# A change to a kernel

A Trainium2 kernel in raw Bass. Each change is traced through the code before it is run; then its result is given, and at the end why.

## The inputs

From the reference program:

~~~python
D_MODEL = 1024
BATCH = 1
SEQ = 1024
DEPTH = 1
DEC_BATCH = 8
DEC_SEQ = 1
PAST_LEN = 1024
PAGE_SIZE = 128
HEAD_DIM = 64
N_HEADS = 8
N_KV_HEADS = 2
GQA_GROUP = N_HEADS // N_KV_HEADS
WINDOW = 128
D_ATTN = N_HEADS * HEAD_DIM
D_KV = N_KV_HEADS * HEAD_DIM
D_LRU = 256
N_LRU_BLOCKS = 4
LRU_BLOCK = D_LRU // N_LRU_BLOCKS
LRU_CONV = 4
LRU_C = 8.0
D_SC = 256
SC_CONV = 3
D_MIX = D_ATTN + D_LRU + D_SC
D_IN = D_ATTN + 2 * D_KV + 2 * D_LRU + 3 * D_SC
D_FF = 2816
FFN_CONV = 3
EPS = 1e-6
kernel_name = "hymba_style_swa_rglru_shortconv_decoder_step"
_drawn_inputs = setup_inputs
def setup_inputs(seed: int = 0) -> dict:
    key = jax.random.key(seed)
    ks = jax.random.split(key, 32)
    nrm = jax.random.normal
    f32 = jnp.float32
    win = min(WINDOW, PAST_LEN)
    u = jax.random.uniform(ks[20], (DEPTH, D_LRU), f32, 0.9, 0.999)
    s = u ** (1.0 / LRU_C)
    lam = jnp.log(s) - jnp.log1p(-s)
    return {
        "x_prompt": nrm(ks[0], (BATCH, SEQ, D_MODEL), f32),
        "x_sample": nrm(ks[1], (DEC_BATCH, DEC_SEQ, D_MODEL), f32),
        "cache_k": nrm(ks[2], (DEPTH, DEC_BATCH, win, N_KV_HEADS, HEAD_DIM), f32),
        "cache_v": nrm(ks[3], (DEPTH, DEC_BATCH, win, N_KV_HEADS, HEAD_DIM), f32),
        "state_rglru": 0.5 * nrm(ks[4], (DEPTH, DEC_BATCH, D_LRU), f32),
        "state_lru_conv": 0.5 * nrm(ks[5], (DEPTH, DEC_BATCH, LRU_CONV - 1, D_LRU), f32),
        "state_sconv": 0.5 * nrm(ks[6], (DEPTH, DEC_BATCH, SC_CONV - 1, D_SC), f32),
        "state_ffn_conv": 0.5 * nrm(ks[7], (DEPTH, DEC_BATCH, FFN_CONV - 1, 2 * D_FF), f32),
        "g_mix": 1.0 + 0.02 * nrm(ks[8], (DEPTH, D_MODEL), f32),
        "w_in": nrm(ks[9], (DEPTH, D_MODEL, D_IN), f32) * D_MODEL ** -0.5,
        "sinks": 0.5 * nrm(ks[10], (DEPTH, N_HEADS), f32),
        "lru_conv_w": nrm(ks[11], (DEPTH, LRU_CONV, D_LRU), f32) * LRU_CONV ** -0.5,
        "lru_conv_b": 0.01 * nrm(ks[12], (DEPTH, D_LRU), f32),
        "lru_wa": nrm(ks[13], (DEPTH, N_LRU_BLOCKS, LRU_BLOCK, LRU_BLOCK), f32) * LRU_BLOCK ** -0.5,
        "lru_ba": 0.01 * nrm(ks[14], (DEPTH, D_LRU), f32),
        "lru_wi": nrm(ks[15], (DEPTH, N_LRU_BLOCKS, LRU_BLOCK, LRU_BLOCK), f32) * LRU_BLOCK ** -0.5,
        "lru_bi": 0.01 * nrm(ks[16], (DEPTH, D_LRU), f32),
        "lru_lambda": lam,
        "sc_conv_w": nrm(ks[17], (DEPTH, SC_CONV, D_SC), f32) * SC_CONV ** -0.5,
        "g_out": 1.0 + 0.02 * nrm(ks[18], (DEPTH, D_MIX), f32),
        "w_out": nrm(ks[19], (DEPTH, D_MIX, D_MODEL), f32) * D_MIX ** -0.5,
        "g_ffn": 1.0 + 0.02 * nrm(ks[21], (DEPTH, D_MODEL), f32),
        "w_up": nrm(ks[22], (DEPTH, D_MODEL, 2 * D_FF), f32) * D_MODEL ** -0.5,
        "ffn_conv_w": nrm(ks[23], (DEPTH, FFN_CONV, 2 * D_FF), f32) * FFN_CONV ** -0.5,
        "w_down": nrm(ks[24], (DEPTH, D_FF, D_MODEL), f32) * D_FF ** -0.5,
        "g_final": 1.0 + 0.02 * nrm(ks[25], (D_MODEL,), f32),
    }
def setup_inputs(seed=0):
    import zlib
    import numpy as np
    out = dict(_drawn_inputs(seed))
    spreads = {}
    factors = {'sinks': 8.0,
     'lru_ba': 8.0,
     'lru_bi': 8.0,
     'g_out': 29.919,
     'g_final': 21.907,
     'g_ffn': 7.19}
    for name, (base, spread) in spreads.items():
        noise = np.random.default_rng([zlib.crc32(name.encode()), seed]).standard_normal(out[name].shape)
        drawn = base * np.exp(spread * noise) if base else spread * noise
        out[name] = __import__('jax').numpy.asarray(drawn.astype(out[name].dtype))
    for name, factor in factors.items():
        out[name] = (out[name] * factor).astype(out[name].dtype)
    return out
~~~

## The kernel

This version passes the check below. Parts that the changes do not touch are left out, as marked.

~~~python
from contextlib import ExitStack
import numpy as np
import concourse.bass as bass
from concourse import mybir
F32 = mybir.dt.float32
F32R = mybir.dt.float32r
ALU = mybir.AluOpType
ACT = mybir.ActivationFunctionType
P = 128
D = 1024
KD = D // P
SEQ = 1024
NS = 8
T = SEQ + NS
NT = 3
TW = T // NT
# ... lines 17 to 22 left out
FF = 2816
NF = FF // P
NG = NF // 2
# ... lines 26 to 29 left out
RAW, SPLIT = 3, 2
# ... lines 31 to 37 left out
T_PAIRS = (range(0, 4), range(4, 6), range(6, 8), range(8, 12))
S_UNITS = (range(0, 4), range(4, 8), range(8, 12), range(0))
# ... lines 40 to 42 left out
HALF = KD // 2
# ... lines 44 to 61 left out
    after, order = {}, []
# ... lines 63 to 137 left out
UP_ORDER = ("p1", "g1", "p6", "p2", "g2", "p7", "p5", "u1", "p4", "u2", "p3")
X_PARTS = ("b11", "b21", "b12", "b22", "D2", "D3", "t2a", "t2b", "D4", "D1")
# ... lines 140 to 143 left out
def product_at(n, name):
    if n == 0:
        return FIRST_ORDER.index(name) + 1
    return len(FIRST_ORDER) + len(UP_ORDER) * (n - 1) + UP_ORDER.index(name) + 1
# ... lines 148 to 156 left out
    return max(product_at(n, p) for p, (part, _, _, _) in PRODUCTS.items() if part == name)
# ... lines 158 to 178 left out
def s_output(u, p):
    m1, m2 = 2 * (u % 4), 2 * (u % 4) + 1
    return {"p2": (m1, 0), "p6": (m1, 1), "p3": (m1, 1), "p5": (m2, 1), "p7": (m2, 1), "p4": (m2, 0)}[p]
LOADS = phases(lambda tp: [("T", tp, c) for c in range(2)], lambda u: [("S", u, c) for c in range(2)])
LOAD_AT = numbered(LOADS)
SPLITS = phases(lambda tp: [("T", tp, c) for c in range(2)], lambda u: [("S", u, p) for p in S_PARTS])
SPLIT_N = numbered(SPLITS)
DONE_N = numbered(phases(lambda tp: [("T", tp, e) for e in ("c0", "m0", "m1")], lambda u: [("S", u, p) for p in S_ORDER]))
READ_N = numbered(phases(lambda tp: [("T", tp, i) for i in range(2)], lambda u: [("S", u, p) for p in S_READS]))
N_SLOTS = DOWN_SLOT0 + len(LOADS)
def x_items(g, names):
    return [(g, name, i) for name in names for i in range(2)]
# ... lines 191 to 196 stand in the diff
        return (S_PARTS.index(x),)
    e = (2 * t_place(n)[1] + x) % 4
    return 2 * e, 2 * e + 1
def split_used(split):
# ... lines 201 to 203 left out
    return DONE_N["S", n, next(p for p in S_ORDER if PRODUCTS[p][0] == x)]
# ... lines 205 to 255 left out
        self.eng, self.sem, self.n = eng, sem, 0
# ... lines 257 to 260 left out
def build(nc, dram, outs):
    ctx = ExitStack()
    with ctx:
        def sb(name, shape, dt=F32):
            return ctx.enter_context(nc.sbuf_tensor(name, shape, dt))
        def sem(name):
            return ctx.enter_context(nc.semaphore(name))
        x_sb = sb("x_sb", [P, KD, T])
# ... lines 269 to 286 left out
        rstd = zb[:, 10, :]
        zb_flat = zb[:, :, :].rearrange("p k t -> p (k t)")
        att = sb("att", [P, 9 * TW])
# ... lines 290 to 320 left out
        eps = sb("eps", [P, 1])
        small = sb("small", [P, 64])
# ... lines 323 to 353 left out
        PADC = SEQ + 2 + 3 * NS
# ... lines 355 to 368 left out
        pair_buf = scratch(2 * T)
        pad_u = sb("pad_u", [P, PADC])[:, :]
        raw_view = [r[:, :] for r in raw] + [att[:, 3 * TW:3 * TW + KD * P]]
        v1, v2, v3 = (att[:, o * TW:(o + 1) * TW] for o in range(3))
        act_f = [att[:, 6 * TW:9 * TW], pair_buf[:, 0:T]]
# ... lines 374 to 380 stand in the diff
        last_sq = [att[:, o:o + TW] for o in (0, TW, 2 * TW, 6 * TW)]
        x2_d = nc.dram_tensor("x2_d", [P, KD, T], F32)
        part_hi = {p: split_hi[e // 2][:, (e % 2) * HALF * P:(e % 2 + 1) * HALF * P] for e, p in enumerate(PART_HOME)}
        part_lo = {p: split_lo[e // 2][:, (e % 2) * HALF * P:(e % 2 + 1) * HALF * P] for e, p in enumerate(PART_HOME)}
        low, high = slice(0, HALF), slice(HALF, KD)
        t0, t1, t2 = (slice(t * TW, (t + 1) * TW) for t in range(NT))
        x_made = {"b11": (low, t0), "b21": (high, t0), "b12": (low, t1), "b22": (high, t1), "t2a": (low, t2), "t2b": (high, t2),
                  "D1": (low, t0), "D2": (high, t1), "D3": (low, t1), "D4": (high, t0)}
        x_home = {"b11": (low, t0), "b21": (high, t0), "b22": (high, t1), "b12": (low, t1), "D1": (low, t1), "t2a": (low, t2), "t2b": (high, t2)}
        x_hi = {p: h_hi[:, k, t] for p, (k, t) in x_home.items()} | {
            f"D{d + 2}": hx_hi[:, d * HALF:(d + 1) * HALF, :] for d in range(3)}
# ... lines 392 to 423 left out
        x2_back = [sem(f"x2_back{m}") for m in range(HALF)]
        x2_last_back = sem("x2_last_back")
        x_part_made, x_hi_ready, x_ready = sem("x_part_made"), sem("x_hi_ready"), sem("x_ready")
        part_sum_ready, part_hi_ready, part_lo_ready = sem("part_sum_ready"), sem("part_hi_ready"), sem("part_lo_ready")
        product_done, read_by_act, read_by_dve = sem("product_done"), sem("read_by_act"), sem("read_by_dve")
        carried, state_out, tap_done, conv_done = sem("carried"), sem("state_out"), sem("tap_done"), sem("conv_done")
# ... lines 430 to 441 left out
        trans_done, probs_t_ready = sem("trans_done"), sem("probs_t_ready")
        s_ready, s_neg_ready, s_exp_done = sem("s_ready"), sem("s_neg_ready"), sem("s_exp_done")
        xc_ready, decay_ready, bx_ready, root_done, gelu_done = sem("xc_ready"), sem("decay_ready"), sem("bx_ready"), sem("root_done"), sem("gelu_done")
# ... lines 445 to 451 stand in the diff
        fin_sq_ready, fin_added, last_sq_ready, last_added, fin_sum_done, fin_root_done = sem("fin_sq_ready"), sem("fin_added"), sem("last_sq_ready"), sem("last_added"), sem("fin_sum_done"), sem("fin_root_done")
        fin_gain_done, fin_rstd_ready, y_ready, y_mid_ready, y_last_ready = sem("fin_gain_done"), sem("fin_rstd_ready"), sem("y_ready"), sem("y_mid_ready"), sem("y_last_ready")
        stage_ready, stored, kv_stored = sem("stage_ready"), sem("stored"), sem("kv_stored")
        def tile(t):
            return slice(t * TW, (t + 1) * TW)
# ... lines 457 to 463 left out
        def unit_block(u, part):
            return down_raw("S", u, int(part[2]) - 1)[:, :, int(part[1]) - 1, :]
        def unit_home(homes, u, part):
            h = S_PARTS.index(part)
            return homes[h // 2][:, (h % 2) * HALF * P:(h % 2) * HALF * P + chunks_of("S", u) * P]
        def unit_sum(u, part):
            return down_sum[SUMS.index(part)][:, 0:chunks_of("S", u) * P]
        def by_chunk(ap):
            return ap.rearrange("p (k c) -> p k c", c=P)
        def item_chunks(item):
            g, _, i = item
# ... lines 475 to 481 stand in the diff
            return (2 * t_place(tp)[1] + c) % 4
        def f32(ap):
            return ap.bitcast(F32)
        block = ctx.enter_context(nc.Block())
        @block.sync
        def _(sp):
            w_dram = dram["w"]
            def load_slot(s):
                u, q = s - FFN_SLOT0, s - DOWN_SLOT0
                if RAW <= s < FFN_SLOT0 + RAW:
                    before = s - RAW
                    sp.wait_ge(w_hi_ready, split_at(before))
                    sp.wait_ge(w_lo_ready, split_at(before))
# ... lines 495 to 499 left out
            def load_down(q):
                kind, n, c = LOADS[q]
                if q < 4:
                    sp.wait_ge(part_lo_ready, parts_by((2 * NF + q) // 2 - 2))
                else:
                    old, o, oc = LOADS[q - 4]
                    sp.wait_ge(down_lo, SPLIT_N[(old, o, oc) if old == "T" else ("S", o, ("a11", "a22")[oc])])
                mp, g = n % 4, group_of(n)
                cols = slice(c * HALF * P + mp % 2 * 2 * P, c * HALF * P + mp % 2 * 2 * P + 2 * P)
                k, first = GROUP_PAIRS[g], down_block(GROUP_PAIR0[g], mp // 2)
                whole = k if g < 2 else k - 1
                to = raw_view[raw_of(DOWN_SLOT0 + q)][:, 0:2 * k * P].rearrange("p (k c) -> p k c", k=k)
                landed = raw_landed[raw_of(DOWN_SLOT0 + q)]
                sp.dma_start(to[:, 0:whole, :], w_dram[first:first + 6 * whole - 5:6, :, cols].rearrange("k p c -> p k c")).then_inc(landed, 16)
                if whole < k:
                    sp.dma_start(to[:, whole, :], w_dram[down_block(NG - 1, mp // 2)][:, cols]).then_inc(landed, 16)
            def store_pair(j):
                sp.wait_ge(pair_ready, j + 1)
                sp.dma_start(act_d[j, 0], act_f[0]).then_inc(act_stored, 16)
                sp.dma_start(act_d[j, 1:3].rearrange("r p t -> p r t"), pair_buf.rearrange("p (r t) -> p r t", r=2)).then_inc(act_stored, 16)
            def load_item(n):
                item = X_ITEMS[n]
# ... lines 522 to 536 stand in the diff
                    n = slice(p * KD * P // 2, (p + 1) * KD * P // 2)
                    sp.dma_start(raw[0][:, n], w_dram[Z_BLOCK[0]][:, n]).then_inc((w0_landed, raw_landed[0])[p], 16)
                sp.dma_start(x_sb[:, k, tile(0)], dram["x"][:, k, tile(0)]).then_inc(x0_landed[p], 16)
            load_slot(1)
            for t in range(1, NT):
                sp.dma_start(x_sb[:, :, tile(t)], dram["x"][:, :, tile(t)]).then_inc(x_landed[t], 16)
# ... lines 543 to 563 left out
            for s in range(OUT_SLOT0, FFN_SLOT0 + RAW + 1):
                load_slot(s)
                if s == OUT_SLOT0 + 2:
                    sp.wait_ge(scratch_free, 1)
                    for m in range(FREE_EARLY[0]):
                        sp.dma_start(x_sb[:, m, :], dram["x"][:, m, :]).then_inc(x_back[m], 16)
                if s == OUT_SLOT0 + 3:
                    sp.wait_ge(task_done, done_at(("norm", "A", 1)))
                    for m in range(*FREE_EARLY):
                        sp.dma_start(x_sb[:, m, :], dram["x"][:, m, :]).then_inc(x_back[m], 16)
                    sp.wait_ge(job_read, OUT_JOB0)
                if OUT_SLOT0 + 4 <= s < OUT_SLOT0 + 4 + KD - FREE_EARLY[1]:
                    m = FREE_EARLY[1] + s - OUT_SLOT0 - 4
                    sp.dma_start(x_sb[:, m, :], dram["x"][:, m, :]).then_inc(x_back[m], 16)
# ... lines 578 to 581 left out
            for n in range(2, NF + 2):
                for h in range(2):
                    if n < NF:
                        load_slot(FFN_SLOT0 + 2 * n + h)
                    else:
# ... lines 587 to 620 stand in the diff
                    n += 1
            assert n == len(X_ITEMS)
            sp.dma_start(outs["ffn_tail"], ffn_tail[:, :]).then_inc(stored, 16)
            sp.dma_start(outs["ffn_sample"], ffn_st[:, :]).then_inc(stored, 16)
            for n in range(4 * NT):
                t, m = (1, 0, 2)[n // 4], slice(n % 4 * 2, n % 4 * 2 + 2)
                if n < 4 + FIN_POOL // 2:
                    sp.wait_ge(y_ready, n + 1)
                elif n < 8:
# ... lines 630 to 632 left out
                sp.dma_start(outs["y"][:, m, tile(t)], x_sb[:, m, tile(t)]).then_inc(stored, 16)
            for t in range(NT):
                sp.wait_ge(x2_stored[t], 16 * HALF)
            for m in range(HALF):
                sp.wait_ge(x2_back[m], 16)
            sp.wait_ge(x2_last_back, 16)
            sp.wait_ge(act_stored, 32 * NG)
# ... lines 640 to 642 left out
        def _(pool):
            link = Link(pool, p_link)
            nc.gpsimd.memset(ones[:, :], 1.0).then_inc(consts_made, 1)
            nc.gpsimd.memset(eps[:, :], EPS).then_inc(consts_made, 1)
# ... lines 647 to 671 left out
            pool.wait_ge(x_ready, len(X_PARTS))
            nc.gpsimd.memset(pad_g[:, 0:2], 0.0)
            nc.gpsimd.memset(pad_u[:, 0:2], 0.0)
            for n in range(NF):
                for c, pad in ((0, pad_g), (1, pad_u)):
                    if n:
                        pool.wait_ge(conv_done, 2 * (n - 1) + (2, 1)[c])
                        pool.wait_ge(state_out, 2 * (n - 1) + c + 1)
                    st = ffn_st[:, 16 * (2 * n + c):16 * (2 * n + c + 1)].rearrange("p (b k) -> p b k", b=NS)
                    nc.gpsimd.tensor_copy(samples(pad)[:, :, 0:2], st).then_inc(carried, 1)
                for c, pad in ((0, pad_g), (1, pad_u)):
# ... lines 683 to 686 left out
                    nc.gpsimd.tensor_copy(st, samples(pad)[:, :, 1:3]).then_inc(state_out, 1)
            pool.wait_ge(fin_gain_done, 4 * len(S_UNITS[2]))
# ... lines 689 to 695 left out
        def _(act):
            link = Link(act, a_link)
            def hi(s):
                act.wait_ge(raw_landed[raw_of(s)], landed_at(s))
                before = split_before(s)
                if before is not None:
                    act.wait_ge(job_done, last_job(before) + 1)
# ... lines 703 to 715 left out
            for t in range(NT):
# ... lines 717 to 728 left out
                if t == 1:
                    nc.scalar.activation(sq_x[0], x_sb[:, :, tile(0)], ACT.Square).then_inc(sq_ready, 1)
                    hi(2)
            root(("norm", "x", 0), rstd[:, tile(0)], D)
            for t in range(1, NT):
                nc.scalar.activation(sq_x[t], x_sb[:, :, tile(t)], ACT.Square).then_inc(sq_ready, 1)
# ... lines 735 to 750 left out
            def lru_sqrt(c):
                act.wait_ge(bx_ready, c + 1)
                nc.scalar.activation(conv_t[:, 0:T], conv_t[:, 0:T], ACT.Sqrt).then_inc(root_done, 1)
# ... lines 754 to 816 left out
            def x2_square(j):
# ... lines 818 to 824 left out
                nc.scalar.activation(x2_sq[i % 2] if i else x2_sum[t], x_sb[:, m, tile(t)], ACT.Square).then_inc(x2_sq_ready, 1)
                if i % 2:
                    ms = slice(m // 2 * 2, m // 2 * 2 + 2)
                    act.dma_start(x2_d[:, ms, tile(t)], x_sb[:, ms, tile(t)]).then_inc(x2_stored[t], 16)
            def x_part_hi(name):
# ... lines 830 to 834 left out
                elif name == "D1":
                    act.wait_ge(product_done, product_at(0, "c22"))
# ... lines 837 to 839 left out
            def part(n, name):
                if n == 0 or n == 1 and name in SUMS:
                    act.wait_ge(job_done, last_job(split_before(FFN_SLOT0 + PART_HOME.index(name) // 2)) + 1)
                else:
                    act.wait_ge(product_done, part_used(n - 1, name))
# ... lines 845 to 917 left out
            def read_v1(n):
                act.wait_ge(product_done, product_at(n, "p1"))
# ... lines 920 to 922 left out
            def read_c11(n):
                act.wait_ge(product_done, product_at(n, "p2"))
                act.wait_ge(conv_done, 2 * n)
                nc.scalar.activation(pad_g[:, 2:2 + TW], bank["A"], ACT.Copy).then_inc(read_by_act, 1)
            def read_first(name):
                act.wait_ge(product_done, product_at(0, name))
                if name in ("c11", "c12"):
                    act.wait_ge(x_ready, len(X_PARTS))
                pad, t = (pad_g, pad_u)[name[1] == "2"], int(name[2]) - 1
                nc.scalar.activation(pad[:, 2 + t * TW:2 + (t + 1) * TW], bank[FIRST_PRODUCTS[name][2]], ACT.Copy).then_inc(read_by_act, 1)
            def read_rest(n, c):
                act.wait_ge(product_done, product_at(n, ("g2", "u2")[c]))
                if n:
                    act.wait_ge(conv_done, 2 * (n - 1) + (2, 1)[c])
                    act.wait_ge(state_out, 2 * (n - 1) + c + 1)
# ... lines 938 to 940 left out
            def tap(n, c):
# ... lines 942 to 945 left out
                if n:
                    act.wait_ge(conv_done, 2 * (n - 1) + (2, 1)[c])
# ... lines 948 to 950 left out
            def silu(n):
                act.wait_ge(conv_done, 2 * n + 2)
                nc.scalar.activation(y_g, y_g, ACT.Silu).then_inc(silu_done, 1)
            def t_hi(tp, c):
                e, s = t_entry(tp, c), down_slot("T", tp, c)
                act.wait_ge(raw_landed[raw_of(s)], landed_at(s))
                if tp < 2:
                    act.wait_ge(product_done, max(part_used(NF - 1, p) for p in PART_HOME[2 * e:2 * e + 2]))
                else:
                    act.wait_ge(down_done, HOME_FREE["T", tp, c])
                n = 2 * chunks_of("T", tp) * P
                nc.scalar.activation(split_hi[e][:, 0:n], raw_view[raw_of(s)][:, 0:n], ACT.Copy).then_inc(down_hi, 1)
            def s_hi(u, part):
                act.wait_ge(down_done, HOME_FREE["S", u, part])
# ... lines 965 to 968 left out
                else:
                    s = down_slot("S", u, int(part[2]) - 1)
                    act.wait_ge(raw_landed[raw_of(s)], landed_at(s))
                    nc.scalar.activation(by_chunk(unit_home(split_hi, u, part)), unit_block(u, part), ACT.Copy).then_inc(down_hi, 1)
# ... lines 973 to 981 stand in the diff
                    act.wait_ge(down_done, DONE_N["S", 4 * g - 1, S_ORDER[S_X.index(name)]])
                nc.scalar.activation(item_home(y_hi, item), item_stage(item), ACT.Copy).then_inc(act_hi_ready, 1)
            def preload(u):
                a, b, _ = S_BANKS[u % 2]
                act.wait_ge(down_done, DONE_N["S", u, "p1"])
                act.wait_ge(down_read, BANK_FREE["S", u, 1])
                nc.scalar.activation(down_ps[b], down_ps[a], ACT.Copy, scale=-1.0).then_inc(preloaded, 1)
            def mid_square(u, p):
                m, t = s_output(u, p)
                k = square_n(u, p)
                act.wait_ge(down_read, READ_N["S", u, p])
# ... lines 993 to 998 left out
                nc.scalar.activation(dst, x_sb[:, m, tile(t)], ACT.Square).then_inc(fin_sq_ready, 1)
                act.wait_ge(fin_sq_ready, k + 1)
                nc.scalar.activation(x_sb[:, m, tile(t)], x_sb[:, m, tile(t)], ACT.Copy, scale=gain_fin[:, m:m + 1]).then_inc(fin_gain_done, 1)
# ... lines 1002 to 1017 left out
            for n in range(1, NF):
                more = n < NF - 1
# ... lines 1020 to 1034 left out
                if more:
                    for name in ("a12", "S3", "S1", "a21"):
                        part(n + 1, name)
                else:
                    item_hi(2)
                    t_hi(0, 1)
                    item_hi(3)
                    t_hi(1, 0)
                read_rest(n, 1)
                if more:
# ... lines 1045 to 1083 stand in the diff
                            item_hi(item)
                            item_hi(item + 1)
                        else:
                            mid_square(u - 1, "p4")
                        t_hi(T_PAIRS[g + 1][0], 0)
                        if not fin:
                            for n in range(item + 2, item + 6):
                                item_hi(n)
                        t_hi(T_PAIRS[g + 1][0], 1)
                        if not fin:
# ... lines 1094 to 1099 left out
                    if fin and p:
                        mid_square(u - 1, "p4")
                    for part in ("a11", "S1", "S2", "a12"):
                        s_hi(u + 1, part)
                    if fin:
                        mid_square(u, "p2")
                    if g != 1 and p in (1, 2):
                        item = X_N[1 + g // 2, "t2a", 0] - 1 + 2 * (p - 1)
                        item_hi(item)
                        item_hi(item + 1)
                    s_hi(u + 1, "S3")
# ... lines 1111 to 1116 stand in the diff
                    ta, tb = T_PAIRS[g + 1]
                    item, u = X_N[g + 1, "D3", 0] - 1, S_UNITS[g + 1][0]
                    t_hi(tb, 0)
                    item_hi(item)
                    item_hi(item + 1)
                    t_hi(tb, 1)
                    item_hi(item + 2)
                    item_hi(item + 3)
                    for n, part in ((4, "a11"), (5, "S1")):
                        item_hi(item + n)
# ... lines 1127 to 1129 left out
            def last_square(m):
                g = next(g for g, ms in enumerate(FIN_GROUPS) if m in ms)
                tp, i = T_PAIRS[3][m // 2], m % 2
                act.wait_ge(down_read, READ_N["T", tp, i])
# ... lines 1134 to 1140 left out
                nc.scalar.activation(dst, x_sb[:, m, tile(2)], ACT.Square).then_inc(last_sq_ready, 1)
            def last_gain(m):
                act.wait_ge(last_sq_ready, m + 1)
                nc.scalar.activation(x_sb[:, m, tile(2)], x_sb[:, m, tile(2)], ACT.Copy, scale=gain_fin[:, m:m + 1]).then_inc(fin_gain_done, 1)
# ... lines 1145 to 1177 left out
        def _(dve):
# ... lines 1179 to 1296 left out
            def sc_conv(c, part):
                tmp, out, w = conv_t[:, 0:YC], y_c[c], lambda k: sc_cw[:, c, k:k + 1]
                if part == 0:
                    V.tensor_copy(sc_stage[:, c, 0:2], pad3[:, SEQ:SEQ + 2])
                    stage = V.tensor_copy(sc_stage[:, c, 2:].rearrange("p (b k) -> p b k", b=NS), samples(pad3, 3)[:, :, 1:3])
                    if c:
                        stage.then_inc(stage_ready, 1)
# ... lines 1304 to 1478 left out
            def x_norm(t, name):
                ks = range(HALF) if name in ("b11", "b12", "t2a") else range(HALF, KD)
                dve.wait_ge(x2_stored[t], 16 * HALF)
# ... lines 1482 to 1488 left out
            def x_part_lo(name):
                dve.wait_ge(x_hi_ready, X_PARTS.index(name) + 1)
                V.tensor_tensor(x_lo[name], x_f[name], f32(x_hi[name]), ALU.subtract).then_inc(x_ready, 1)
# ... lines 1492 to 1626 left out
            def read_v2(n):
                dve.wait_ge(product_done, product_at(n, "p6"))
                dve.wait_ge(read_by_act, act_read(n, "V1"))
                V.tensor_tensor(v2, v1, bank["B"], ALU.subtract).then_inc(read_by_dve, 1)
            def read_v3(n):
                dve.wait_ge(product_done, product_at(n, "p7"))
                V.tensor_tensor(v3, bank["B"], v1, ALU.subtract).then_inc(read_by_dve, 1)
            def read_c22(n):
                dve.wait_ge(product_done, product_at(n, "p5"))
                dve.wait_ge(read_by_dve, dve_read(n, "V3"))
                V.tensor_tensor(pad_u[:, 2 + TW:2 + 2 * TW], v3, bank["C"], ALU.subtract).then_inc(read_by_dve, 1)
            def read_c21(n):
                dve.wait_ge(product_done, product_at(n, "p4"))
                V.tensor_tensor(pad_u[:, 2:2 + TW], bank["B"], v1, ALU.subtract).then_inc(read_by_dve, 1)
            def read_c12(n):
                dve.wait_ge(product_done, product_at(n, "p3"))
# ... lines 1643 to 1649 left out
            def tap_2(n, c):
                pad, tmp, y, k = (pad_g, pad_u)[c], (tmp_g, tmp_u)[c], (y_g, y_u)[c], 3 * (2 * n + c) + 2
                V.scalar_tensor_tensor(out=y[:, 0:SEQ], in0=pad[:, 2:2 + SEQ], scalar=ffn_cw[:, k:k + 1], in1=tmp[:, 0:SEQ],
                                       op0=ALU.mult, op1=ALU.add)
                V.scalar_tensor_tensor(out=y[:, SEQ:], in0=samples(pad, 3)[:, :, 2], scalar=ffn_cw[:, k:k + 1],
                                       in1=tmp[:, SEQ + 2:YC:3], op0=ALU.mult, op1=ALU.add).then_inc(conv_done, 1)
            def act_mult(n):
                dve.wait_ge(silu_done, n + 1)
                if n > 1:
                    dve.wait_ge(act_stored, 32 * (n // 2))
                V.tensor_tensor(act_f[n % 2], y_g, y_u, ALU.mult).then_inc(act_ready, 1)
            def pair_diffs(j):
# ... lines 1662 to 1666 left out
                V.tensor_tensor(act_diff[:, tile(2)], f1[:, tile(0)], act_diff[:, tile(1)], ALU.subtract).then_inc(pair_ready, 1)
            def t_lo(tp, c):
                e, s, n = t_entry(tp, c), down_slot("T", tp, c), 2 * chunks_of("T", tp) * P
                dve.wait_ge(down_hi, SPLIT_N["T", tp, c])
                V.tensor_tensor(split_lo[e][:, 0:n], raw_view[raw_of(s)][:, 0:n], f32(split_hi[e][:, 0:n]), ALU.subtract).then_inc(down_lo, 1)
            def s_lo(u, part):
                dve.wait_ge(down_hi, SPLIT_N["S", u, part])
                hi_, lo_ = unit_home(split_hi, u, part), unit_home(split_lo, u, part)
                if part in SUMS:
                    V.tensor_tensor(lo_, unit_sum(u, part), f32(hi_), ALU.subtract).then_inc(down_lo, 1)
                else:
                    V.tensor_tensor(by_chunk(lo_), unit_block(u, part), by_chunk(f32(hi_)), ALU.subtract).then_inc(down_lo, 1)
            def unit_sums(u):
                for c in range(2):
                    s = down_slot("S", u, c)
                    dve.wait_ge(raw_landed[raw_of(s)], landed_at(s))
                if u:
                    dve.wait_ge(down_lo, SPLIT_N["S", u - 1, "S4"])
                n = len(SUMS) * u
                for k, (name, a, b) in enumerate((("S1", "a21", "a22"), ("S2", "a11", "S1"), ("S3", "a11", "a21"), ("S4", "a12", "S2"))):
                    if b in SUMS:
                        dve.wait_ge(down_sum_ready, n + SUMS.index(b) + 1)
                    right = by_chunk(unit_sum(u, b)) if b in SUMS else unit_block(u, b)
                    V.tensor_tensor(by_chunk(unit_sum(u, name)), unit_block(u, a), right, ALU.add).then_inc(down_sum_ready, 1)
            def item_lo(n):
                item = X_ITEMS[n]
                dve.wait_ge(act_hi_ready, n + 1)
                V.tensor_tensor(item_home(y_lo, item), item_stage(item), f32(item_home(y_hi, item)), ALU.subtract).then_inc(act_split, 1)
            def s_read(u, p):
                m, t = s_output(u, p)
                dve.wait_ge(down_done, DONE_N["S", u, p])
                if u < HALF:
                    dve.wait_ge(x2_back[u], 16)
                if p in ("p7", "p3"):
                    dve.wait_ge(down_read, READ_N["S", u, {"p7": "p5", "p3": "p6"}[p]])
                src = down_ps[S_BANKS[u % 2][S_BANK[p]]]
                y = x_sb[:, m, tile(t)]
                V.tensor_tensor(y, y, src, ALU.subtract if p in ("p5", "p6") else ALU.add).then_inc(down_read, 1)
            def t_read(tp, i):
                m = 2 * (tp % 4) + i
                dve.wait_ge(down_done, DONE_N["T", tp, ("m0", "m1")[i]])
                dve.wait_ge(x2_last_back, 16)
                y = x_sb[:, m, tile(2)]
                V.tensor_tensor(y, y, down_ps[T_BANKS[tp][i]], ALU.add).then_inc(down_read, 1)
# ... lines 1711 to 1726 left out
            def fin_reciprocal(n):
                t = (1, 0, 2)[n]
                dve.wait_ge(fin_root_done, n + 1)
                V.reciprocal(rstd[:, tile(t)], rstd[:, tile(t)]).then_inc(fin_rstd_ready, 1)
            def fin_scale(t, m, ready):
                V.tensor_tensor(x_sb[:, m:m + 2, tile(t)], x_sb[:, m:m + 2, tile(t)],
                                rstd[:, tile(t)].unsqueeze(1).broadcast_to([P, 2, TW]), ALU.mult).then_inc(ready, 1)
# ... lines 1734 to 1751 left out
            for n in range(1, NF):
                more = n < NF - 1
# ... lines 1754 to 1780 left out
                if more:
                    part_rest(n + 1, "S3")
                    part_rest(n + 1, "S1")
                else:
                    t_lo(0, 1)
                    item_lo(3)
                read_c21(n)
                if more:
                    part_rest(n + 1, "a21")
                else:
                    t_lo(1, 0)
                if n % 2 == 0:
# ... lines 1793 to 1835 stand in the diff
                    p = u - S_UNITS[g][0]
                    if p:
                        s_read(u - 1, "p4")
                    if u == 0:
                        s_lo(0, "a22")
                        item_lo(16)
                        item_lo(17)
                    else:
                        s_lo(u, "a22")
                    if fin and p:
                        mid_add(u - 1, "p3")
# ... lines 1847 to 1876 stand in the diff
                    s_read(u, "p5")
                    s_lo(u + 1, "S1")
                    if fin and p:
                        mid_add(u - 1, "p4")
                    s_read(u, "p6")
                    s_lo(u + 1, "S2")
                    s_read(u, "p2")
                    s_lo(u + 1, "a12")
                    s_read(u, "p7")
# ... lines 1886 to 1940 left out
            dve.wait_ge(fin_gain_done, 4 * len(S_UNITS[2]))
# ... lines 1942 to 1948 left out
            for m in range(0, KD, 2):
                dve.wait_ge(fin_gain_done, 4 * len(S_UNITS[2]) + m + 2)
                fin_scale(2, m, y_last_ready)
        @block.tensor
        def _(pe):
# ... lines 1954 to 2016 left out
            def task(name):
                same = SIDE if name in SIDE else MAIN
                n = same.index(name)
                if n:
                    before = same[n - 1]
                    if name == ("pv", 0):
                        pe.wait_ge(read_v, read_at(("sample", 0)))
                    pe.wait_ge(read_a if ORDER[TASK[before]][1] == "A" else read_v, read_at(before))
# ... lines 2025 to 2152 left out
            def first_product(name):
                *pairs, to = FIRST_PRODUCTS[name]
                for c, (part, x) in enumerate(pairs):
                    pe.wait_ge(part_lo_ready, part_at(0, part))
                    pe.wait_ge(x_ready, X_PARTS.index(x) + 1)
# ... lines 2158 to 2162 left out
                ins.then_inc(product_done, 1)
            def product(n, name):
                part, x, to, fresh = PRODUCTS[name]
                pe.wait_ge(part_lo_ready, part_at(n, part))
                pe.wait_ge(x_ready, len(X_PARTS))
                if name == "p2":
                    pe.wait_ge(read_by_act, act_read(n, "V1"))
                if name in ("p7", "p4", "p3"):
                    pe.wait_ge(read_by_dve, dve_read(n, {"p7": "V2", "p4": "V3", "p3": "c22"}[name]))
                if name in ("p1", "g1", "u1"):
                    pe.wait_ge(read_by_act, act_read(n - 1, {"p1": "c11", "g1": "g", "u1": "u"}[name]))
                if name in ("p6", "p5"):
                    before = {"p6": "c21", "p5": "c12"}[name]
                    if n == 1:
                        pe.wait_ge(read_by_act, act_read(0, before))
                    else:
                        pe.wait_ge(read_by_dve, dve_read(n - 1, before))
# ... lines 2180 to 2185 left out
                ins.then_inc(product_done, 1)
            def t_pair(tp):
                n = chunks_of("T", tp)
                f, at = t_place(tp)
                for c in range(2):
                    pe.wait_ge(down_lo, SPLIT_N["T", tp, c])
                    if at == 0 or f == 2:
                        pe.wait_ge(act_split, X_N[group_of(tp), T_X[c], 1])
                    e = t_entry(tp, c)
                    for i in range(2):
                        if c == 0:
                            m = 2 * tp + i
                            if f:
                                pe.wait_ge(down_read, BANK_FREE["T", tp, i])
                                if tp == T_PAIRS[3][1]:
                                    pe.wait_ge(fin_added, 4 * len(S_UNITS[2]) - 2)
                            elif m in (3, 4, 6):
                                pe.wait_ge(read_by_act, act_read(NF - 1, {3: "c11", 4: "g", 6: "u"}[m]))
                            elif m in (5, 7):
                                pe.wait_ge(read_by_dve, dve_read(NF - 1, {5: "c21", 7: "c12"}[m]))
# ... lines 2206 to 2216 left out
            def s_product(u, p):
                part, x, _, _ = PRODUCTS[p]
                n, b = chunks_of("S", u), S_BANK[p]
                pe.wait_ge(down_lo, SPLIT_N["S", u, part])
                if u % 4 == 0:
                    pe.wait_ge(act_split, X_N[group_of(u), x, 1])
                if p == "p1":
                    pe.wait_ge(down_read, BANK_FREE["S", u, 0])
                if p == "p5":
                    pe.wait_ge(down_read, BANK_FREE["S", u, 2])
                if p == "p6":
                    pe.wait_ge(preloaded, u + 1)
                if p in ("p7", "p3", "p4"):
                    pe.wait_ge(down_read, READ_N["S", u, {"p7": "p6", "p3": "p5", "p4": "p7"}[p]])
# ... lines 2231 to 2257 left out
            pe.wait_ge(fin_added, square_n(S_UNITS[2][-1], "p3") - 1)
            pe.wait_ge(down_read, READ_N["S", S_UNITS[2][-2], "p3"])
            fin_sum(total_sq[1], True, True).then_inc(fin_sum_done, 1)
            t_pair(tb)
            pe.wait_ge(fin_added, square_n(S_UNITS[2][-1], "p4") - 1)
# ... lines 2263 to 2346 left out
~~~

## The check

Each version is built for the chip and then run in the instruction-level simulator with its race detector on. The run must end, and the outputs must be finite and agree with the reference within bounds. A version can fail by a data race, a semaphore race, a deadlock, NaN or inf, wrong values, a read of memory that it has not written, or a refusal by the build. The simulator fills memory that was never written with NaN and refuses most reads of bytes that still belong to an earlier tile.

## Change 1, to the kernel above

~~~diff
--- before.py
+++ after.py
@@ -191,6 +191,17 @@
 T_X = ("t2a", "t2b")
 X_ITEMS = x_items(0, T_X) + x_items(0, S_X) + x_items(1, T_X) + x_items(1, S_X) + x_items(2, S_X) + x_items(2, T_X)
 X_N = numbered(X_ITEMS)
+EARLY = 3
+STAGES = 5
+SKIP_U = 52
+def stage_of(n):
+    if n < EARLY:
+        return STAGES + n
+    return 1 if n == SKIP_U else (n - EARLY) % STAGES
+def stage_before(n):
+    return max((k for k in range(n) if stage_of(k) == stage_of(n)), default=None)
+def stage_uses(n):
+    return sum(stage_of(k) == stage_of(n) for k in range(n + 1))
 def halves_of(split):
     kind, n, x = split
     if kind == "S":
@@ -374,7 +385,9 @@
         act_diff = pair_buf[:, T:]
         s_flat = zb[:, 8:10, :].rearrange("p k t -> p (k t)")
         part_sum = [s_flat[:, i * HALF * P:(i + 1) * HALF * P] for i in range(len(SUMS))]
-        stage = [s_flat[:, o:o + 2 * TW].rearrange("p (c t) -> p c t", c=2) for o in (0, 2 * TW, 4 * TW)]
+        stage = [b.rearrange("p (c t) -> p c t", c=2) for b in (
+            rstd[:, 0:2 * TW], s_flat[:, 0:2 * TW], s_flat[:, 2 * TW:4 * TW], s_flat[:, 4 * TW:6 * TW], pad_u[:, 0:2 * TW],
+            pair_buf[:, 0:2 * TW], pair_buf[:, 2 * TW:4 * TW], pair_buf[:, 4 * TW:6 * TW])]
         act_d = nc.dram_tensor("act_d", [NG, 3, P, T], F32)
         down_sum = [att[:, o:o + HALF * P] for o in (0, HALF * P, 6 * TW, 6 * TW + HALF * P)]
         total_sq = [pad_u[:, t * TW:(t + 1) * TW] for t in range(2)]
@@ -445,7 +458,7 @@
         att_ready, b_ready, c_ready, ab_ready, cm_ready = sem("att_ready"), sem("b_ready"), sem("c_ready"), sem("ab_ready"), sem("cm_ready")
         scratch_free = sem("scratch_free")
         silu_done, act_ready, pair_ready, act_stored = sem("silu_done"), sem("act_ready"), sem("pair_ready"), sem("act_stored")
-        act_landed = [sem(f"act_landed{p}") for p in range(3)]
+        act_landed = [sem(f"act_landed{p}") for p in range(STAGES + EARLY)]
         act_hi_ready, act_split = sem("act_hi_ready"), sem("act_split")
         down_hi, down_lo, down_sum_ready = sem("down_hi"), sem("down_lo"), sem("down_sum_ready")
         down_done, down_read, preloaded = sem("down_done"), sem("down_read"), sem("preloaded")
@@ -475,7 +488,7 @@
             return slice(2 * i, min(2 * i + 2, GROUP_PAIRS[g]))
         def item_stage(item):
             ks = item_chunks(item)
-            return stage[(X_N[item] - 1) % 3][:, 0:ks.stop - ks.start, :]
+            return stage[stage_of(X_N[item] - 1)][:, 0:ks.stop - ks.start, :]
         def item_home(homes, item):
             return homes[item[1]][:, item_chunks(item), :]
         def t_entry(tp, c):
@@ -522,15 +535,20 @@
                 g, name, _ = item
                 ks = item_chunks(item)
                 j, (row, t) = GROUP_PAIR0[g], X_ROW[name]
-                if n < 3:
+                before = stage_before(n)
+                if before is not None:
+                    sp.wait_ge(act_split, before + 1)
+                elif n < EARLY:
+                    sp.wait_ge(act_stored, 32 * (NG - 1))
+                elif n == EARLY + STAGES - 1:
+                    sp.wait_ge(conv_done, 2 * (NF - 1) + 1)
+                    sp.wait_ge(state_out, 2 * NF)
+                elif n > EARLY:
                     sp.wait_ge(part_lo_ready, parts_by(NF - 1))
                 else:
-                    sp.wait_ge(act_split, n - 2)
+                    sp.wait_ge(x_ready, len(X_PARTS))
                 sp.wait_ge(act_stored, 32 * (j + GROUP_PAIRS[g]))
-                sp.dma_start(item_stage(item), act_d[j + ks.start:j + ks.stop, row, :, tile(t)].rearrange("k p t -> p k t")).then_inc(act_landed[n % 3], 16)
-            def load_x2(mp):
-                m = slice(2 * mp, 2 * mp + 2)
-                sp.dma_start(x_sb[:, m, 0:2 * TW], x2_d[:, m, 0:2 * TW]).then_inc(x2_back[mp], 16)
+                sp.dma_start(item_stage(item), act_d[j + ks.start:j + ks.stop, row, :, tile(t)].rearrange("k p t -> p k t")).then_inc(act_landed[stage_of(n)], 16)
             for p in range(4):
                 k = slice(2 * p, 2 * p + 2)
                 if p < 2:
@@ -587,34 +605,26 @@
                         load_down(2 * (n - NF) + h)
                 if n % 2 == 0 and n >= 4:
                     store_pair(n // 2 - 2)
-            for n in range(4):
+                if n == NF:
+                    for k in range(4):
+                        load_item(k)
+            for n in range(4, 7):
                 load_item(n)
-            for q in (4, 5, 6):
+            for q in range(4, 8):
                 load_down(q)
-            load_item(4)
-            load_item(5)
-            load_down(7)
-            store_pair(NG - 1)
-            load_item(6)
             load_item(7)
-            load_down(8)
-            sp.wait_ge(act_stored, 32 * NG)
-            sp.wait_ge(state_out, 2 * NF)
-            sp.dma_start(x_sb[:, :, tile(2)], x2_d[:, :, tile(2)]).then_inc(x2_last_back, 16)
-            for n in range(8, 18):
-                load_item(n)
-                if n in (9, 11, 13):
-                    load_down(9 + (n - 9) // 2)
-                if n in (12, 15):
-                    load_x2((n - 12) // 3)
-            load_x2(2)
-            load_x2(3)
+            for q in range(8, 12):
+                load_item(2 * q - 8)
+                load_item(2 * q - 7)
+                load_down(q)
+            load_item(16)
+            load_item(17)
             n = 18
             for q in range(12, len(LOADS)):
                 load_down(q)
                 kind, u, c = LOADS[q - 4]
-                more = {("S", 0): (1, 1), ("S", 1): (1, 1), ("S", 2): (1, 1), ("S", 3): (3, 4), ("T", 4): (2, 2), ("T", 5): (1, 0),
-                        ("S", 6): (1, 2), ("S", 7): (3, 3), ("T", 6): (2, 2), ("T", 7): (1, 0),
+                more = {("S", 0): (1, 1), ("S", 1): (1, 1), ("S", 2): (2, 2), ("S", 3): (2, 4), ("T", 4): (2, 2),
+                        ("S", 6): (2, 3), ("S", 7): (1, 4), ("T", 6): (2, 2),
                         ("S", 8): (1, 1), ("S", 9): (1, 1)}.get((kind, u), (0, 0))[c]
                 for _ in range(more):
                     load_item(n)
@@ -973,9 +983,10 @@
             def item_hi(n):
                 item = X_ITEMS[n]
                 g, name, _ = item
-                act.wait_ge(act_landed[n % 3], 16 * (n // 3 + 1))
+                act.wait_ge(act_landed[stage_of(n)], 16 * stage_uses(n))
                 if g == 0:
-                    act.wait_ge(product_done, product_at(NF - 1, {"t2a": "p1", "t2b": "p2"}.get(name, UP_ORDER[-1])))
+                    act.wait_ge(product_done, product_at(NF - 1, {"t2a": "p1", "t2b": "p2", "b11": "p6", "D1": "p7", "D2": "p5", "b21": "u1",
+                                                                  "D3": "p4", "b22": "u2", "D4": "p3"}[name]))
                 elif name in T_X:
                     act.wait_ge(down_done, DONE_N["T", 4 * g - 1, "m1"])
                 else:
@@ -1045,39 +1056,50 @@
                     part(n + 1, "a22")
                 tap(n, 1)
             tap(NF - 1, 0)
+            def store_last_pair():
+                act.wait_ge(pair_ready, NG)
+                act.dma_start(act_d[NG - 1, 0], act_f[0]).then_inc(act_stored, 16)
+                act.dma_start(act_d[NG - 1, 1:3].rearrange("r p t -> p r t"), pair_buf.rearrange("p (r t) -> p r t", r=2)).then_inc(act_stored, 16)
+            def load_x2():
+                act.wait_ge(act_stored, 32 * NG)
+                act.wait_ge(state_out, 2 * NF)
+                act.dma_start(x_sb[:, :, tile(2)], x2_d[:, :, tile(2)]).then_inc(x2_last_back, 16)
+                for mp in range(HALF):
+                    m = slice(2 * mp, 2 * mp + 2)
+                    act.dma_start(x_sb[:, m, 0:2 * TW], x2_d[:, m, 0:2 * TW]).then_inc(x2_back[mp], 16)
             t_hi(1, 1)
+            item_hi(4)
+            item_hi(5)
             silu(NF - 1)
             t_hi(2, 0)
-            item_hi(4)
-            item_hi(5)
-            t_hi(2, 1)
             item_hi(6)
             item_hi(7)
+            t_hi(2, 1)
+            store_last_pair()
+            for n in range(8, 12):
+                item_hi(n)
             t_hi(3, 0)
-            item_hi(8)
-            item_hi(9)
+            load_x2()
             t_hi(3, 1)
-            item_hi(10)
-            item_hi(11)
+            item_hi(12)
+            item_hi(13)
             s_hi(0, "a11")
             s_hi(0, "S1")
-            item_hi(12)
-            item_hi(13)
             s_hi(0, "S2")
             s_hi(0, "a12")
             item_hi(14)
             item_hi(15)
-            item_hi(16)
-            item_hi(17)
             s_hi(0, "S3")
             s_hi(0, "S4")
-            nc.scalar.activation(small[:, 62:63], eps[:, 0:1], ACT.Sqrt)
             for g in range(3):
                 fin = g == 2
                 for u in S_UNITS[g]:
                     p = u - S_UNITS[g][0]
                     s_hi(u, "a22")
                     preload(u)
+                    if u == 0:
+                        item_hi(16)
+                        item_hi(17)
                     if p == HALF - 1:
                         if not fin:
                             item = X_N[g + 1, "b11", 0] - 1
@@ -1111,6 +1133,8 @@
                     if fin:
                         mid_square(u, "p7")
                     s_hi(u + 1, "S4")
+                    if u == S_UNITS[1][1]:
+                        nc.scalar.activation(small[:, 62:63], eps[:, 0:1], ACT.Sqrt)
                     if fin:
                         mid_square(u, "p3")
                 if not fin:
@@ -1793,43 +1817,40 @@
                     pair_diffs(n // 2 - 1)
             read_c12(NF - 1)
             tap_1(NF - 1, 1)
+            tap_2(NF - 1, 1)
             t_lo(1, 1)
-            tap_2(NF - 1, 1)
             tap_1(NF - 1, 0)
             tap_2(NF - 1, 0)
+            item_lo(4)
+            item_lo(5)
             act_mult(NF - 1)
             pair_diffs(NG - 1)
             t_lo(2, 0)
-            item_lo(4)
-            item_lo(5)
-            t_lo(2, 1)
             item_lo(6)
             item_lo(7)
+            t_lo(2, 1)
+            for n in range(8, 12):
+                item_lo(n)
             t_lo(3, 0)
-            item_lo(8)
-            item_lo(9)
+            unit_sums(0)
             t_lo(3, 1)
-            unit_sums(0)
-            item_lo(10)
-            item_lo(11)
+            item_lo(12)
+            item_lo(13)
+            s_lo(0, "a11")
+            s_lo(0, "S1")
             for i in range(2):
                 t_read(0, i)
-            s_lo(0, "a11")
-            s_lo(0, "S1")
-            t_read(1, 0)
-            item_lo(12)
-            item_lo(13)
             s_lo(0, "S2")
             s_lo(0, "a12")
+            t_read(1, 0)
             t_read(1, 1)
-            t_read(2, 0)
             item_lo(14)
             item_lo(15)
             s_lo(0, "S3")
             s_lo(0, "S4")
-            t_read(2, 1)
-            for i in range(2):
-                t_read(3, i)
+            for tp in (2, 3):
+                for i in range(2):
+                    t_read(tp, i)
             for g in range(3):
                 fin = g == 2
                 for u in S_UNITS[g]:
@@ -1847,30 +1868,30 @@
                     if p == HALF - 1:
                         if fin:
                             mid_add(u - 1, "p4")
-                        else:
-                            item = X_N[g + 1, "b11", 0] - 1
-                            item_lo(item)
-                            item_lo(item + 1)
                         s_read(u, "p5")
                         t_lo(T_PAIRS[g + 1][0], 0)
                         s_read(u, "p6")
                         if not fin:
+                            item = X_N[g + 1, "b11", 0] - 1
+                            item_lo(item)
+                            item_lo(item + 1)
+                        s_read(u, "p2")
+                        if not fin:
                             item_lo(item + 2)
                             item_lo(item + 3)
-                        s_read(u, "p2")
-                        if not fin:
-                            item_lo(item + 4)
-                            item_lo(item + 5)
+                        s_read(u, "p7")
                         t_lo(T_PAIRS[g + 1][0], 1)
-                        s_read(u, "p7")
                         if fin:
                             mid_add(u, "p2")
                         else:
-                            item_lo(item + 6)
-                            item_lo(item + 7)
+                            item_lo(item + 4)
+                            item_lo(item + 5)
                         s_read(u, "p3")
                         if fin:
                             mid_add(u, "p7")
+                        else:
+                            item_lo(item + 6)
+                            item_lo(item + 7)
                         continue
                     unit_sums(u + 1)
                     s_lo(u + 1, "a11")
~~~

### Trace

1. Hunks in order.
- Adds `EARLY`, `STAGES`, `SKIP_U`, `stage_of`, `stage_before`, `stage_uses`.
- `stage` grows from three to eight views: `rstd`, three of `s_flat`, `pad_u`, three of `pair_buf`.
- `act_landed` grows to eight semaphores; `item_stage` uses `stage_of`.
- `load_item` gets new waits; `load_x2` leaves SP.
- SP's tail loses `store_pair(NG - 1)`, `sp.wait_ge(act_stored, 32 * NG)` and the x2 loads, and its load order changes.
- `item_hi` waits on finer product counts.
- ACT gains `store_last_pair` and `load_x2`; the item order changes; the Sqrt preload moves.
- DVE reorders `tap_2`, `item_lo`, `unit_sums(0)`, `t_read` and the group-boundary `item_lo` calls.

2. Stage arithmetic. `HALF` is 4 and seven S names make 14 items, so group 0 is items 0 to 17, group 1 is 18 to 35 and group 2 is 36 to 53. Items 0, 1, 2 take stages 5, 6, 7. Item 3 takes 0, items 4 to 7 take 1 to 4, item 8 takes 0 again. Item 52 would take 49 % 5 = 4 and is sent to stage 1, whose last user is item 49; the load waits for `act_split` 50. Item 53 takes 50 % 5 = 0, after item 48. `stage_uses` counts the skip too, so each 16-step wait on `act_landed` agrees with the loads on that stage. Sizes: TW is 344; `rstd` has 1032 columns against 688, `pad_u` 1050 against 688, and `s_flat` and `pair_buf` hold exactly 6 × 344 = 2064. The views fit.

3. Can items 0 to 2 overwrite pair data in `pair_buf`? They load at `n == NF` after `store_pair(9)`, with `act_stored` 32 × 10 = 320, so pairs 0 to 9 have left. The next writer is `act_mult(21)` into `act_f[1]`, which is `pair_buf[:, 0:T]`. DVE runs it after `item_lo` 0 to 3 and after `tap_1(NF-1, 1)` and `tap_1(NF-1, 0)`, whose `link` waits cover DVE's own earlier reads, and each `item_lo(n)` waits for `act_hi_ready` n + 1, so both readers precede. This closes.

4. First uses of stages 0 to 4. Item 3 in `rstd` waits for all of `x_ready`, after the FFN normalisation. Items 4, 5, 6 in `s_flat` wait for `parts_by(NF - 1)`, the low splits that follow the reads of `part_sum`. Item 7 in `pad_u` waits for `conv_done` 43 and `state_out` 44. DVE runs `tap_2(NF-1, 1)` before `tap_2(NF-1, 0)`, so 43 is the u convolution, and Pool's sample copies are out. This closes.

5. Late uses against the final norm. `total_sq` is `pad_u[:, 0:2*TW]`; stage 4's last item is 47, consumed before unit 8 begins, and item 52 is kept off it. Item 53 sits in `rstd` tiles 0 and 1. `item_hi(53)` is issued at p = 2 of group 2, and the PE waits for `act_split` of t2b in the T pair ahead of the visible `fin_sum`. The exact root lines are left out; no fault shows.

6. Does the new product map in `item_hi` free the right homes? t2a, t2b keep p1, p2; the other seven waits climb through p6, p7, p5, u1, p4, u2, p3 in `UP_ORDER`. The table of homes is left out, so the last reader of each cannot be checked.

7. Deadlock over the last pair. ACT runs `item_hi(4)`, `item_hi(5)`, `silu(21)`, `t_hi(2,0)`, items 6 and 7, `t_hi(2,1)`, then waits for `pair_ready` 11. DVE needs `item_lo` 4 and 5, then `act_mult(21)`, which needs `silu_done` and 320 of `act_stored`, then `pair_diffs(10)`. Everything asked of ACT precedes its wait. SP's items 8 to 11 wait for `act_split` 4 to 7, supplied by `item_lo` 3 to 6. No cycle appears.

8. The removed block carried `sp.wait_ge(act_stored, 32 * NG)`. Besides the x2 loads, it preceded `load_down(9)`, issued after `load_item(9)`. What depended on that? `down_sum` lies in `att`: columns 0, 512, 2064 and 2576, each 512 wide. `act_f[0]` is `att[:, 6 * TW:9 * TW]`, columns 2064 to 3095. So sums S3 and S4 overlie the activation of an even block, and `act_mult(20)` left the first half of pair 10 there. Its store is now ACT's `act.dma_start(act_d[NG - 1, 0], act_f[0])`.

9. In the old order `unit_sums(0)` waited for the landing of `("S", 0, 1)`, load 9, which SP issued only after `act_stored` reached 352. The stored bytes were therefore read before S3 was written.

10. In the new order, what precedes DVE's `unit_sums(0)`? It comes after `t_lo(3, 0)` and before `t_lo(3, 1)`. Its own waits are `raw_landed` for loads 8 and 9, and `down_sum_ready`. SP before load 9 waits for `act_split` up to 7, `down_lo` of T pair 2, and `act_stored` 32 × 4 = 128 for group 0 items. None is 352.

11. Does ACT supply it instead? `load_x2` has `act.wait_ge(act_stored, 32 * NG)`, but stands after `t_hi(3, 0)` and before `t_hi(3, 1)`. DVE's `t_lo(3, 0)` needs only `t_hi(3, 0)`, and `item_lo` 8 to 11 only `item_hi` 8 to 11. These follow the store's issue, not its completion. `t_lo(3, 1)` would inherit the wait, yet `unit_sums(0)` stands ahead of it.

12. Could another order save it? The Trainium skill's DMA page says that the ordering an author has is the completion semaphore, at its full count. The store increments `act_stored`, and nothing upstream of S3's write reads that total. `down_done` behind `t_hi(3, 0)` comes from T pairs whose printed waits are `act_split`, `down_lo` and bank reads, again not the last store. `act_mult(21)` asks only for 320. So the DMA's read of `att[:, 2064:3096]` and DVE's writes of S3 at 2064 to 2575 and S4 at 2576 to 3087 are unordered.

13. The moved x2 loads keep `act_stored` 352 and `state_out` 44 on ACT and come after `pair_diffs(10)`, so they add no visible fault. `s_read` and `t_read` still wait on `x2_back` and `x2_last_back`.

14. Weighing: step 6 rests on an unseen table and is only possible. Steps 10 to 12 leave a write-after-read on `att` that no printed wait orders, present in every build; whether values also suffer depends on timing. The forecast is that the race detector reports the last pair's store against the S3 and S4 sums.

Verdict before the run: it fails with a data race (chance of passing: 14 in 100).

### Result

The version failed with a data race.

~~~text
RaceCondition: Single-core race (core 0)
WRITE(att) without proper synchronization with prior op READ(att) that updates act_stored to 336, but this WRITE only waited on act_stored >= 320. The prior op is SDMA packets on HWDGE queue of Activation (qActDynamicHW) engines 0,1,2,3,4,5,6,7,8,9,10,11,12,13,14,15 (#13 on engine 0).
Prior Instruction I-2671 : ACT DMACopy wait:S[pair_ready]>=11 out=[dt.float32@act_d_set+3962880:[[1032, 128], [1, 1032]]] in=[dt.float32@att_set+2064:[[3096, 128], [1, 1032]]] queue=qActDynamicHW mode=Copy oob_is_err=True cce_op=AluOpType.bypass single_packet=False ant_dge_precooked=True  update:S[act_stored]+=16
Current Instruction I-5540 : DVE TensorTensor out=[dt.float32@att_set+2064:[[3096, 128], [1, 512]]] in=[dt.float32@raw2_set:[[1024, 128], [256, 4], [1, 128]], dt.float32@raw2_set+128:[[1024, 128], [256, 4], [1, 128]]] op=AluOpType.add  update:S[down_sum_ready]++1
~~~

## Trying a fix

Steps 8 to 12 found this fault: I-2671 is the `act_f[0]` store reading `att` from 2064, and I-5540 is the S3 sum. DVE's only wait there is `act_mult`'s 320; `unit_sums(0)` needs 352, which also covers S4.

~~~diff
--- before.py
+++ after.py
@@ -1833,4 +1833,5 @@
                 item_lo(n)
             t_lo(3, 0)
+            dve.wait_ge(act_stored, 32 * NG)
             unit_sums(0)
             t_lo(3, 1)
~~~

At 352 both stores of pair 10 have landed, so S3 and S4 are written after their reads. No cycle arises: ACT issues those stores before `t_hi(3, 0)`, and they need only `pair_ready` 11, which DVE has given earlier. Their increments follow `act_mult(21)`'s wait for 320, so earlier waits stay sound. The remaining risk is a second race behind the first, most likely in `item_hi`'s new product map or the late stage reuse, whose tables are partly left out. Chance of passing: 80 in 100.

The patched version passed the check.

The run confirms that the 352 wait removes the race, and the check reports no second fault; the patched version was not run on a chip. It cures the fault, with S1 and S2 held too, though the store reads neither, so their overlap with it is given up. "DVE's only wait there" holds for `act_stored` alone: `unit_sums(0)` also waits on `raw_landed` and `down_sum_ready`. "They need only `pair_ready` 11" omits ACT's earlier waits in program order.

## Why change 1 failed

The rule, from the Trainium skill's DMA page: a DMA is known to be complete once its completion semaphore has reached the full count. A compute engine's write over bytes that the DMA reads is safe when it is ordered after that count, directly or through other waits.

Before the change, SP waited for that count ahead of `load_down(9)`, and `unit_sums(0)` waits for load 9's landing, so the landing implied that the stores were finished.

On a chip the store could send sums instead of activations; whether timing permits that is not run.

The trace in hindsight. The forecast was right, and steps 8 to 12 decided it. Step 10 is incomplete: it lists 128 for group 0, while items 0 to 2 also wait for 320, still short of 352. The message names S3's write only; S4's overlap is by arithmetic.

Steps 5 and 6 rested on left-out lines (the final root, the table of homes). The patched version keeps the stage map, the finer `product_done` waits, the last-pair order of step 7 and the moved x2 loads of step 13, and it passed, so those doubts are settled for the simulator.

To carry over. When a store and its completion wait move to another queue, list every buffer whose reuse was ordered through that wait indirectly, such as by a later load's landing, and check that each writer is still ordered after the full count, by its own wait or through other waits.
